# A change to a kernel

A Trainium2 kernel in raw Bass. Each change is traced through the code before it is run; then its result is given, and at the end why.

## The inputs

From the reference program:

~~~python
D_MODEL = 1024
BATCH = 1
SEQ = 512
DEPTH = 2
GRID_W = 64
CTX_LEN = 256
N_MIXERS = 2
N_A_LAYERS = (DEPTH + 1) // 2
N_B_LAYERS = DEPTH // 2
CHUNK = 64
EPS = 1e-6
N_MOD = 6
A_HEADS = 8
A_DK = D_MODEL // 16
A_DV = D_MODEL // 8
A_PROJ = 2 * A_HEADS * A_DK + 2 * A_HEADS * A_DV + 4 * A_HEADS
CONV_W = 5
B_HEADS = 8
B_DK = D_MODEL // B_HEADS
B_DV = D_MODEL // B_HEADS
B_PROJ = 2 * B_HEADS * B_DK + 2 * B_HEADS * B_DV
ROPE_BASE = 10000.0
N_EXPERTS = 16
EXPERT_FF = D_MODEL
CAPACITY_FACTOR = 2
DEPTH_2 = 1
MIX_WIDTH = D_MODEL
DA_HEADS = 4
DA_QK_DIM = 64
DA_V_DIM = 2 * DA_QK_DIM
DA_WIDTH = DA_HEADS * DA_V_DIM
GLA_HEADS = 4
GLA_V_DIM = 64
GLA_K_DIM = GLA_V_DIM // 2
GLA_WIDTH = GLA_HEADS * GLA_V_DIM
GLA_GATE_RANK = 16
GLA_GATE_NORM = 16.0
GLA_CHUNK = 64
POOL_WINDOWS = (2, 4, 8, 16)
POOL_GROUPS = 4
POOL_WIDTH = MIX_WIDTH - DA_WIDTH - GLA_WIDTH
POOL_GROUP_DIM = POOL_WIDTH // POOL_GROUPS
DA_Q_COLS = DA_HEADS * 2 * DA_QK_DIM
DA_V_COLS = DA_WIDTH
def setup_inputs(seed=0):
    out = dict(first_inputs(seed))
    for name, value in second_inputs(seed + 1).items():
        if name != "x":
            out[name + "_2"] = value
    return out
def setup_inputs(seed=0):
    import zlib
    import numpy as np
    out = dict(_drawn_inputs(seed))
    spreads = {}
    factors = {'norm_mix_g': 4.553,
     'norm_ffn_g': 4.888,
     'mlstm_conv_b': 8.0,
     'mlstm_igate_b': 8.0,
     'mlstm_head_norm_g': 5.833,
     'ret_group_norm_g': 8.0,
     'lambda_vecs_2': 5.166,
     'gla_gate_b_2': 5.596}
    for name, (base, spread) in spreads.items():
        noise = np.random.default_rng([zlib.crc32(name.encode()), seed]).standard_normal(out[name].shape)
        drawn = base * np.exp(spread * noise) if base else spread * noise
        out[name] = jnp.asarray(drawn.astype(out[name].dtype))
    for name, factor in factors.items():
        out[name] = (out[name] * factor).astype(out[name].dtype)
    return out
~~~

## The kernel

This version passes the check below. Parts that the changes do not touch are left out, as marked.

~~~python
from contextlib import ExitStack
import numpy as np
import concourse.bass as bass
from concourse import mybir
F32 = mybir.dt.float32
U32 = mybir.dt.uint32
ACT = mybir.ActivationFunctionType
ALU = mybir.AluOpType
AX_X = mybir.AxisListType.X
P = 128
D = 1024
KT = D // P
LAT, CTX = 512, 256
TOK = LAT + CTX
LT, CT = LAT // P, CTX // P
TT = LT + CT
# ... lines 17 to 19 left out
HEADS = 8
A_DK, DV = 64, 128
# ... lines 22 to 83 left out
        self.ones = sb("ones", [P, P])
    def col(self, name, n=0):
        return self.vec[:, VEC_AT[name] + n, :]
# ... lines 87 to 89 left out
def square_sums(ctx, nc, K, name, parts, ready, sq=None, pairs=False):
    if sq is None:
        sq = ctx.enter_context(nc.sbuf_tensor(f"{name}_sq", [P, 2, TOK], F32))
    def squares(act, sig, c=None):
# ... lines 94 to 104 left out
        step = Steps(pool, sig["sq_summed"])
# ... lines 106 to 116 left out
        self.first = [0]
# ... lines 118 to 121 left out
        self.sig = Signals(nc, name)
# ... lines 123 to 133 left out
    def fill(self, sp, free, limit=None):
# ... lines 135 to 148 left out
class Modulations:
    def __init__(self, nc, ctx, K, dram, sig, name, parts):
        sb = lambda n, s: ctx.enter_context(nc.sbuf_tensor(f"{name}_{n}", s, F32))
        pb = lambda n, s: ctx.enter_context(nc.psum_tensor(f"{name}_{n}", s, F32))
        self.K, self.dram, self.sig, self.parts = K, dram, sig, parts
# ... lines 154 to 157 left out
        sig = self.sig
# ... lines 159 to 173 left out
        sig, K = self.sig, self.K
# ... lines 175 to 178 left out
        bias = K.vec[:, at:at + KT, 0].rearrange("p (c b) -> p c b", b=2)
# ... lines 180 to 193 left out
    def __init__(self, nc, ctx, K, dram, sig, name, parts, room=None, blocks=None):
        sb = lambda n, s: ctx.enter_context(nc.sbuf_tensor(f"{name}_{n}", s, F32))
        self.K, self.dram, self.sig, self.parts = K, dram, sig, parts
# ... lines 197 to 199 left out
        self.bank = bank = ctx.enter_context(nc.psum_tensor(f"{name}_ada_ps", [P, 512], F32))
# ... lines 201 to 208 left out
        sig = self.sig
# ... lines 210 to 219 left out
    def turn(self, pe, n):
        pe.wait_ge(self.sig["ada_row"], n + 1)
        for b in range(2):
            mm = pe.transpose(self.ps_t[:, b * P:(b + 1) * P], self.row[:, b * P:(b + 1) * P], self.K.ident[:])
        mm.then_inc(self.sig["ada_turned"], 1)
# ... lines 225 to 230 left out
        self.K, self.dram, self.sig, self.rooms = K, dram, Signals(nc, "late"), (sixth, last)
# ... lines 232 to 240 left out
        sig = self.sig
# ... lines 242 to 256 left out
        K = self.K
        dve.wait_ge(self.sig["turned"], 1)
        turned = self.ps_t.rearrange("p (b c r) -> p c b r", b=2, c=4)
        bias = K.cols("ada_b", KT).rearrange("p (c b) -> p c b", b=2)
# ... lines 261 to 263 left out
def first_stage(nc, K, dram, prefetch):
    sig = Signals(nc, "first")
    with ExitStack() as ctx:
# ... lines 267 to 269 left out
        root = K.total[:, 0:TT, 0]
        halves = ((0, KT // 2), (KT // 2, KT))
        with nc.Block() as block:
# ... lines 273 to 300 left out
            def _(pe):
                pe.wait_ge(sig["ones"], 1)
                for k in range(KT):
                    pe.wait_ge(sig["squared"], k + 1)
                    rows = slice(32 * (k % 4), 32 * (k % 4) + 32)
                    for a, b in BOTH:
                        mm = pe.matmul(ps_q[rows, a:b], K.ones[:, 0:32], K.h[:, k, a:b], start=(k < 4), stop=(k >= 4),
                                       skip_group_check=True)
# ... lines 309 to 324 left out
def dense(nc, K, dram, name, feed, rhs, segments, evacuate, by_token=0, engine="vector", beside=None, limit=None, between=None):
# ... lines 326 to 328 left out
    sig = Signals(nc, name)
# ... lines 330 to 401 left out
def seven(nc, K, dram, name, feed, rhs, sums, evacuate, make=True, by_token=False, mods=(), room=None, on_scalar=None,
# ... lines 403 to 411 left out
    sig = Signals(nc, name)
# ... lines 413 to 428 left out
    with ExitStack() as ctx:
        S = ctx.enter_context(nc.sbuf_tensor(f"{name}_s", [P, 2, 3, hk, width], F32))
        keep = ctx.enter_context(nc.sbuf_tensor(f"{name}_keep", [P, 4, N], F32))
        first, fifth, U, V = (keep[:, n] for n in range(4))
        ps = ctx.enter_context(nc.psum_tensor(f"{name}_ps", [P, 7, 512], F32))
        side = SideModulations(nc, ctx, K, dram, sig, name, mods, room) if mods else None
        bank = lambda c, n: ps[:, 6 if n == 3 else 3 * (c % 2) + n, 0:N]
# ... lines 436 to 439 left out
        with nc.Block() as block:
# ... lines 441 to 460 left out
            def _(pe):
# ... lines 462 to 465 left out
                for c, (g, t) in enumerate(items):
# ... lines 467 to 470 left out
                    for at, p in enumerate(order(c)):
# ... lines 472 to 503 left out
                        for k in range(hk):
# ... lines 505 to 507 left out
                            mm = pe.matmul(bank(c, b), lhs, mov, start=(begin and k == 0), stop=(k == hk - 1),
                                           skip_group_check=True)
# ... lines 510 to 607 left out
def silu_behind(out, width):
    def first(act, n, a, b, psum):
# ... lines 610 to 622 left out
class Norm:
    def __init__(self, K, segments, gain, shift, given=False, late=None):
        self.K, self.segments, self.gain, self.shift, self.given, self.late = K, segments, gain, shift, given, late
        self.tiles = segments[-1][1] // P
    def begin(self, nc, ctx, sig, name, ps, columns):
        self.sig, self.ps, self.columns = sig, ps, columns
        sb = lambda n, s: ctx.enter_context(nc.sbuf_tensor(f"{name}_{n}", s, F32))
        self.root = sb("norm_root", [P, TT])
# ... lines 631 to 634 left out
        K, sig = self.K, self.sig
# ... lines 636 to 645 left out
    def scalar(self, act, meanwhile=None):
        K, sig = self.K, self.sig
        if not self.given:
            act.wait_ge(sig["norm_summed"], 1)
            act.activation(self.root[:, 0:self.tiles], self.columns[:, 0:self.tiles], ACT.Sqrt, bias=K.col("eps"),
                           scale=1.0 / D).then_inc(sig["norm_root"], 1)
# ... lines 652 to 661 left out
    def vector(self, dve):
        K, sig, n = self.K, self.sig, self.tiles
        inverse = K.total[:, 0:n, 0]
        if not self.given:
            inverse = self.root[:, 0:n]
            dve.wait_ge(sig["norm_root"], 1)
            dve.reciprocal(inverse, inverse).then_inc(sig["norm_inverse"], 1)
            dve.wait_ge(sig["norm_inverse"], 1)
        dve.tensor_tensor(self.diag[:, 0:n], K.ident[:].unsqueeze(1).to_broadcast([P, n, P]),
                          inverse.unsqueeze(2).to_broadcast([P, n, P]), ALU.mult).then_inc(sig["norm_diag"], 1)
        dve.wait_ge(sig["norm_spread"], 1)
        for k in range(KT):
# ... lines 674 to 676 left out
            ins.then_inc(sig["scaled" if self.shift else "normed"], 1)
# ... lines 678 to 681 left out
class DoubleNorm:
    def __init__(self, K, once):
        self.K, self.once = K, once
    def begin(self, nc, ctx, sig, name, ps, columns):
        self.sig, self.ps = sig, ps
# ... lines 687 to 689 left out
    def wait(self, eng, k):
        eng.wait_ge(self.sig["normed"], k + 1)
# ... lines 692 to 696 left out
    def scalar(self, act):
        K, sig = self.K, self.sig
        act.wait_ge(sig["norm_mean"], 1)
        act.activation(self.s[:], self.mean[:], ACT.Sqrt, bias=K.col("eps"), scale=1.0 / D).then_inc(sig["norm_root"], 1)
        act.wait_ge(sig["norm_spread"], 2)
        act.activation(self.once[:], self.ps[:, LAT:2 * LAT], ACT.Copy).then_inc(sig["once"], 1)
    def vector(self, dve):
        K, sig = self.K, self.sig
        step = Steps(dve, sig["norm_dve"])
        r = K.total[:, 0:LT, 0]
        spread = lambda col: (K.ident[:].unsqueeze(1).to_broadcast([P, LT, P]), col.unsqueeze(2).to_broadcast([P, LT, P]))
# ... lines 708 to 713 left out
        dve.tensor_tensor(self.diag[:, 0], *spread(self.s[:]), ALU.mult).then_inc(sig["norm_diag"], 1)
        dve.tensor_tensor(self.diag[:, 1], *spread(r), ALU.mult).then_inc(sig["norm_diag"], 1)
        dve.wait_ge(sig["norm_spread"], 1)
        for k in range(KT):
            dve.scalar_tensor_tensor(K.h[:, k, 0:LAT], K.x[:, k, 0:LAT], self.gains[:, k, :], self.ps[:, 0:LAT],
                                     ALU.mult, ALU.mult).then_inc(sig["normed"], 1)
        dve.wait_ge(sig["once"], 1)
def modulated_norm(K, layer, part, segments, given=False, late=None):
# ... lines 722 to 727 left out
def add_gated(K, layer, part):
    def evacuate(dve, step, n, a, b, psum, extra):
        cuts = [a] + [LAT] * (a < LAT < b) + [b]
        for a0, b0 in zip(cuts, cuts[1:]):
            gate = K.mod[:, layer, int(a0 >= LAT), (3 * part + 2) * KT + n, :]
# ... lines 733 to 738 left out
def log_sigmoid_on_vector(dve, steps, sig, key, z, y, s, t, out, scale=1.0):
    steps(dve.scalar_tensor_tensor(y, z, -1.0, z, ALU.mult, ALU.max))
    dve.sem_inc(sig[key + "_abs"], 1)
# ... lines 742 to 752 left out
def log_sigmoid_on_scalar(act, sig, key, y):
    act.wait_ge(sig[key + "_abs"], 1)
    act.activation(y, y, ACT.Exp, scale=-1.0).then_inc(sig[key + "_exp"], 1)
def route(nc, K, dram, layer, nt, streams, router, router_landed, ids, norm, prefetch):
    name = f"route{layer}"
    T = nt * P
    sig = Signals(nc, name)
    with ExitStack() as ctx:
# ... lines 761 to 773 left out
        table = sb("table", [P, 1])
        pb = lambda n, s: ctx.enter_context(nc.psum_tensor(f"{name}_{n}", s, F32))
# ... lines 776 to 884 left out
def experts_stage(nc, K, dram, layer, segments):
    nt = LT if len(segments) == 1 else TT
    both = nt == TT
# ... lines 888 to 904 left out
    with ExitStack() as ctx:
# ... lines 906 to 911 left out
        sig = Signals(nc, name)
# ... lines 913 to 923 left out
        with ExitStack() as sub:
            sbs = lambda n, s: sub.enter_context(nc.sbuf_tensor(f"{name}_{n}", s, F32))
# ... lines 926 to 933 left out
            sq = ring[:, 0:2].rearrange("p s m d -> p (s m d)").rearrange("p (n t) -> p n t", t=LAT)
            table = sbs("table", [P, 1])
# ... lines 936 to 966 left out
            with nc.Block() as block:
# ... lines 968 to 996 left out
                def _(pe):
                    def add_alone(e, batch):
# ... lines 999 to 1001 left out
                        if both:
                            for u in batch:
                                r, dt = units[u]
                                t0, t1, _, _ = streams[r]
                                for tt in range(t0, t1):
                                    pe.matmul(ps[:, room(u), (tt - t0) * P:(tt - t0 + 1) * P],
                                              acc_tok[:, tt, dt * P:(dt + 1) * P], K.ident[:], start=(tt == t0), stop=False,
                                              skip_group_check=True)
# ... lines 1010 to 1022 left out
                    def add_last(batch):
                        for u in batch:
                            if u >= BANKS:
                                pe.wait_ge(sig["summed"], u - BANKS + 1)
                        spread_result(batch, last_y, LAST % 2, bank, True, "turned")
                    def token_sums(batch):
                        for u in batch:
                            r, dt = units[u]
                            t0, t1, _, _ = streams[r]
                            pe.wait_ge(sig["squared"], u + 1)
                            for q in range(t1 - t0):
                                mm = pe.matmul(ps[32 * q:32 * q + 32, 7, r * P:(r + 1) * P], weigh[:, dt],
                                               sq[:, u % 8, q * P:(q + 1) * P], start=(u == 0), stop=(dt == KT - 1),
                                               skip_group_check=True)
# ... lines 1037 to 1084 left out
                def _(act):
                    def gate(e):
                        act.wait_ge(sig["w_used"], used_up(e, GATE))
                        if e >= 1:
                            act.wait_ge(sig["hid"], e)
                        ins = act.activation(silu[:, 0:2].rearrange("p g c -> p (g c)"), lat_ps(GATE), ACT.Silu)
                        if both:
                            ins = act.activation(silu[:, 2], ctx_ps(GATE), ACT.Silu)
                        ins.then_inc(sig["silu"], 1)
# ... lines 1094 to 1106 left out
                    for u, (r, dt) in enumerate(units):
                        t0, t1, _, _ = streams[r]
                        act.wait_ge(sig["summed"], u + 1)
                        if u >= 8:
                            act.wait_ge(sig["sq_summed"], u - 7)
                        act.activation(sq[:, u % 8, 0:span(u)], K.x[:, dt, t0 * P:t1 * P], ACT.Square).then_inc(sig["squared"], 1)
# ... lines 1113 to 1120 left out
                    act.activation(K.total[:, 0:nt, 0], sums_by_token[:, :, 0], ACT.Sqrt, bias=K.col("eps"),
                                   scale=1.0 / D).then_inc(sig["root"], 1)
                @block.vector
                def _(dve):
# ... lines 1125 to 1198 left out
                    for u in range(len(units)):
# ... lines 1200 to 1202 left out
                        add(u, bank(u)).then_inc(sig["summed"], 1)
                    dve.wait_ge(sig["root"], 1)
# ... lines 1205 to 1214 left out
def mlstm_gates(nc, ctx, K, dram, w, landed, gate_rows, gate_tok, v, chunks):
# ... lines 1216 to 1233 left out
    def turn(pe, sig):
        pe.wait_ge(sig["m_exp"], 1)
        for n, u, rows in ((0, 0, gate_rows[:, 0]), (0, 1, gate_rows[:, 2]), (1, 0, weights[:, 1])):
            for tt in range(TT):
                mm = pe.transpose(turned[n][:, u * TT + tt], rows[:, tt * P:(tt + 1) * P], K.ident[0:R, 0:R])
        mm.then_inc(sig["turned"], 1)
# ... lines 1240 to 1246 left out
    def chain(dve, sig):
        step = Steps(dve, sig["dve"])
# ... lines 1249 to 1253 left out
        for kind, (t, bias) in enumerate(((ig, "ig_b"), (fg, "fg_b"))):
# ... lines 1255 to 1281 left out
        dve.sem_inc(sig["rows"], 1)
# ... lines 1283 to 1319 left out
    sig = chunks["sig"]
# ... lines 1321 to 1325 left out
def mlstm_attention(nc, K, dram, qk, v, o, gate_room, gate_tok, room, chunks):
    sig, E, W, decay = (chunks[n] for n in ("sig", "E", "W", "decay"))
# ... lines 1328 to 1331 left out
    with ExitStack() as ctx:
# ... lines 1333 to 1338 left out
        pb = lambda n, s: ctx.enter_context(nc.psum_tensor(f"mlstm_{n}", s, F32))
        ps_s, ps_o, ps_u = pb("pss", [P, 1024]), pb("pso", [P, 4, 512]), pb("psu", [P, 2, 512])
# ... lines 1341 to 1352 left out
        with nc.Block() as block:
# ... lines 1354 to 1370 left out
            def _(pe):
# ... lines 1372 to 1403 left out
                def outs(h, q):
# ... lines 1405 to 1407 left out
                    if n >= 2:
                        pe.wait_ge(sig["normed"], n - 1)
# ... lines 1410 to 1417 left out
                    for b in range(2):
                        t = 2 * q + b
                        for d in range(2):
                            if place[d][t]:
                                mm = pe.matmul(out(n)[:, b, d], W[p % 2][half(h), d, tile(t)],
                                               state[half(h), p % 2, d, place[d][t] - 1], start=False, stop=True,
                                               skip_group_check=True)
# ... lines 1425 to 1450 left out
            def _(act):
                def exps(h, d, tiles):
                    act.wait_ge(sig["masked"], h + 1)
                    for t in tiles:
                        ins = act.activation(E[:, h % 4, d, tile(t)], E[:, h % 4, d, tile(t)], ACT.Exp,
                                             bias=gate_tok[:, t, 32 * d + h:32 * d + h + 1])
                    if d == 1 and t == TT - 1:
                        ins.then_inc(sig["exped"], 1)
                def first(h, q):
# ... lines 1460 to 1463 left out
                    ins.then_inc(sig["first"], 1)
                def squares(h, tiles):
                    act.wait_ge(sig["normed"], unit(h, 3))
                    for t in tiles:
                        if h:
                            act.wait_ge(sig["squared"], TT * (h - 1) + t + 1)
                        act.activation(K.sumsq[:, tile(t)], y[:, h, t], ACT.Square, accum_out=ss[:, h, t:t + 1]
                                       ).then_inc(sig["squared"], 1)
                def root(p):
                    act.wait_ge(sig["squared"], TT * (2 * p + 2))
                    act.activation(ss[:, 2 * p:2 * p + 2], ss[:, 2 * p:2 * p + 2], ACT.Sqrt, bias=K.col("eps"),
                                   scale=1.0 / DV).then_inc(sig["root"], 1)
# ... lines 1476 to 1500 left out
            def _(dve):
                step = Steps(dve, sig["dve"])
                def weigh(h):
# ... lines 1504 to 1510 left out
                    dve.sem_inc(sig["used"], 1)
                def scale_k(p):
# ... lines 1513 to 1521 left out
                    dve.sem_inc(sig["used"], 1)
# ... lines 1523 to 1544 left out
                def invert(h, q):
# ... lines 1546 to 1551 left out
                    dve.reciprocal(rv, rv).then_inc(sig["r"], 1)
                def second(h, q):
                    n = unit(h, q)
                    dve.wait_ge(sig["r"], n + 1)
                    dve.wait_ge(sig["first"], n + 1)
# ... lines 1557 to 1559 left out
                    ins.then_inc(sig["normed"], 1)
                def scale_y(h):
                    if h % 2 == 0:
                        dve.wait_ge(sig["root"], h // 2 + 1)
                        dve.reciprocal(ss[:, h:h + 2], ss[:, h:h + 2]).then_inc(sig["inverted"], 1)
# ... lines 1565 to 1567 left out
                def gate(h):
                    dve.wait_ge(sig["filled"], turn_of[f"y{h}"] + 1)
                    dve.scalar_tensor_tensor(o[:, h], ps_s[:, 0:TOK], K.col("head_norm_g", h), o[:, h], ALU.mult,
                                             ALU.mult).then_inc(sig["used"], 1)
# ... lines 1572 to 1610 left out
def mlstm_layer(nc, K, dram):
    with ExitStack() as ctx:
# ... lines 1613 to 1624 left out
        with ExitStack() as sub:
            sbs = lambda n, s: sub.enter_context(nc.sbuf_tensor(f"mlstm_{n}", s, F32))
# ... lines 1627 to 1629 left out
            def evacuate_o(act, sig, n, ps, done):
                act.activation(o[:, n], ps[:, 0:TOK], ACT.Sigmoid).then_inc(done, 1)
# ... lines 1632 to 1638 left out
        halves = four_sums((K.h[:].rearrange("p k t -> p (k t)"), 4, TOK // 2))
        seven(nc, K, dram, "mout", feed, o, halves, add_gated(K, 0, 0), mods=[(1, 0), (1, 1)],
              beside=sums_beside(ctx, nc, K, "mout", TOK))
        feed.release()
def mlstm_projections(nc, K, dram, feed, qk, v, o, gate_room, gate_w, gate_w_landed):
    with ExitStack() as ctx:
# ... lines 1645 to 1651 left out
        with ExitStack() as early:
            CTX_AT, WIDE = LAT + 4, TOK + 2
            halves = four_sums((o[:].rearrange("p k t -> p (k t)"), 4, TOK // 2))
# ... lines 1655 to 1690 left out
            def silu(act, sig, c, before=1):
                if c >= before:
                    act.wait_ge(sig["conv"], PER_PAIR * (c + 1 - before))
                    for n in (2 * c - 2, 2 * c - 1):
                        act.activation(qk[:, n, 0:TOK], qk[:, n, 0:TOK], ACT.Silu, bias=K.col("conv_b", n))
# ... lines 1696 to 1705 left out
            def evacuate_v(dve, step, tt, c, psum, extra):
                by_head = lambda t: None if t is None else t.rearrange("p (h c) -> p h c", h=2)
                return plus(dve, v[:, tt, 2 * c:2 * c + 2, 0:DV], by_head(psum), by_head(extra))
# ... lines 1709 to 1713 left out
class Rope:
    def __init__(self, nc, ctx, dram, v):
        sb = lambda n, s: ctx.enter_context(nc.sbuf_tensor(f"rope_{n}", s, F32))
        self.dram = dram
# ... lines 1718 to 1725 left out
    def turn(self, dve, sig, x, u):
        step = Steps(dve, sig["rope"], 3 * u)
        wide = lambda t: t[:].unsqueeze(1).to_broadcast([P, 4, LAT])
        xv = x[:, 4 * u:4 * u + 4, 0:LAT]
        dve.wait_ge(sig[f"swapped_{u}"], 64)
        step(dve.tensor_tensor(self.swapped[:, u], self.swapped[:, u], wide(self.sin), ALU.mult))
        step(dve.tensor_tensor(xv, xv, wide(self.cos), ALU.mult))
        step(dve.tensor_tensor(xv, xv, self.swapped[:, u], ALU.add))
# ... lines 1734 to 1739 left out
    def turn_k(self, k):
        def work(dve, sig, c):
            if c in (1, 2):
                dve.wait_ge(sig["rope_tables"], 32)
                self.turn(dve, sig, k, c - 1)
        return work
    def load_q(self, q):
        def work(pool, sig):
            self.swap(pool, sig, q)
            pool.wait_ge(sig["means"], 1)
            for tt in range(TT):
                pool.tensor_tensor(self.by_head[:, tt], self.by_head[:, tt],
                                   self.mean[:, tt].unsqueeze(2).to_broadcast([P, HEADS, DV]), ALU.subtract)
        return work
    def turn_q(self, q):
        def work(dve, sig, c):
            if c == 0:
                dve.tensor_reduce(self.mean[:], self.by_head, AX_X, ALU.add).then_inc(sig["added"], 1)
                dve.wait_ge(sig["added"], 1)
                dve.tensor_scalar(self.mean[:], self.mean[:], 1.0 / DV, None, ALU.mult).then_inc(sig["means"], 1)
            elif c < 3:
                self.turn(dve, sig, q, c - 1)
        return work
def retention_layer(nc, K, dram):
    SCALE = DV ** -0.5
    NL, NC = 7 * P, 5 * P
    with ExitStack() as ctx:
# ... lines 1767 to 1769 left out
        k = sb("k", [P, HEADS, TOK])
# ... lines 1771 to 1774 left out
        halves = four_sums((flat(q), 2, TOK // 2), (flat(g), 2, TOK // 2))
# ... lines 1776 to 1781 left out
        with ExitStack() as sub:
            rope = Rope(nc, sub, dram, v)
            seven(nc, K, dram, "rq", feed, latents, tails(K), add_into(q), after=rope.turn_k(k),
                  beside={"gpsimd": rope.load_k(k)})
            first, others = silu_behind(g, LAT)
            seven(nc, K, dram, "rg", feed, latents, tails(K), add_into(g), make=False, on_scalar=first, after=rope.turn_q(q),
                  beside={"gpsimd": rope.load_q(q), "scalar": others}, limit=feed.first[4] + 2)
        sig = Signals(nc, "ret")
        with ExitStack() as sub:
            sbs = lambda n, s: sub.enter_context(nc.sbuf_tensor(f"reta_{n}", s, F32))
            idle = feed.slots[:, 2:4].rearrange("p s n -> p (s n)")
            tables, at = [], 0
            for width in (NL, NL, NL, NC, NC):
                tables.append(idle[:, at:at + width])
                at += width
            later, sooner, once, ctx_f, ctx_b = tables
            logg, la, lb, lc = (sbs(n, [P, 16]) for n in ("logg", "la", "lb", "lc"))
# ... lines 1799 to 1805 stand in the diff
            side = SideModulations(nc, sub, K, dram, sig, "ret", [(1, 2), (1, 3), (1, 4), (1, 5)],
                                   blocks=K.x[:, :, LAT:TOK].rearrange("p (q c) n -> p q c n", q=2))
            with nc.Block() as block:
                @block.sync
# ... lines 1810 to 1815 stand in the diff
                def _(pe):
                    def mix(h):
                        pe.wait_ge(sig["weighted"], TT * (h + 1))
                        if h >= 2:
                            pe.wait_ge(sig["copied"], h - 1)
                        for j in range(TT):
# ... lines 1822 to 1837 stand in the diff
                                pe.wait_ge(sig["weighted"], u - 3)
# ... lines 1839 to 1851 stand in the diff
                    act.wait_ge(sig["tables"], 80)
# ... lines 1853 to 1866 stand in the diff
                        act.activation(lat_w[:], later, ACT.Copy, scale=logg[:, h:h + 1]).then_inc(sig["lat_later"], 1)
                        act.wait_ge(sig["lat_log"], h + 1)
                        act.activation(lat_w[:], lat_w[:], ACT.Exp).then_inc(sig["lat_exp"], 1)
# ... lines 1870 to 1882 stand in the diff
                    log_sigmoid_on_vector(dve, step, sig, "g", K.cols("decay_logit", 16), la[:], lb[:], lc[:], logg[:])
                    dve.sem_inc(sig["logg"], 1)
                    dve.wait_ge(sig["tables"], 80)
                    def gate(h):
                        dve.wait_ge(sig["squared"], h + 1)
                        step(dve.scalar_tensor_tensor(y[:, h], ps_y[:, h % 2], K.col("ret_gn_g", h), g[:, h], ALU.mult,
# ... lines 1889 to 1898 stand in the diff
                                                      ALU.mult, ALU.add))
                        dve.sem_inc(sig["lat_log"], 1)
                        dve.wait_ge(sig["lat_exp"], h + 1)
                        step(dve.tensor_tensor(lat_w[:], lat_w[:], once, ALU.mult))
                        dve.wait_ge(sig["ctx_exp"], h + 1)
                        step(dve.tensor_tensor(ctx_w[:], ctx_w[:], ctx_x[:], ALU.add))
                        if h >= 2:
                            dve.wait_ge(sig["mixed"], h - 1)
                        for j in range(TT):
                            dve.wait_ge(sig["scores"], h * TT + j + 1)
                            w = lat_w[:, (3 - j) * P:(3 - j) * P + LAT] if j < LT else ctx_w[:, (5 - j) * P:(5 - j) * P + LAT]
                            dve.scalar_tensor_tensor(prob[:, h % 2, j], ps_s[:, (h * TT + j) % 4], SCALE, w, ALU.mult,
                                                     ALU.mult).then_inc(sig["weighted"], 1)
# ... lines 1912 to 1927 stand in the diff
        feed.release()
def hybrid_tables(nc, ctx, dram, mixed):
    sb = lambda n, s: ctx.enter_context(nc.sbuf_tensor(f"hyt_{n}", s, F32))
    NB = 5 * P
    T = {"w_lr": sb("w_lr", [P, KT, 32]), "gla_gate_w": sb("gate_w", [P, P]), "keep": sb("keep", [P, LAT]),
         "causal": sb("causal", [P, P]), "heads": sb("heads", [P, GLA_HEADS * GLA_DV]), "reverse": sb("reverse", [P, P]),
         "spread": sb("spread", [P, 4, 32]), "back": sb("back", [P, 3, P]), "rel_bias": sb("rel", [32, DA_HEADS])}
    T["pool_w"] = sb("pool_w", [P, 2, P])
    flat = mixed[:].rearrange("p k t -> p (k t)")
    T["bucket"], T["never"], T["by_dist"] = flat[0:32, 0:NB], flat[0:DA_HEADS, NB:2 * NB], flat[0:DA_HEADS, 2 * NB:3 * NB]
    T["slanted"] = mixed[:, 4:8]
    def load(pool, sig):
        for n in ("w_lr", "bucket", "rel_bias", "never", "gla_gate_w", "spread", "back", "reverse", "keep", "causal", "heads"):
            dst = T[n] if n in ("bucket", "never") else T[n][:]
            pool.dma_start(dst, dram[n]).then_inc(sig["tables"], 16)
        pool.memset(T["pool_w"][:], 0.0).then_inc(sig["pool_clear"], 1)
        pool.wait_ge(sig["pool_clear"], 1)
        for g in range(4):
            rows = slice(64 * (g % 2), 64 * (g % 2) + 64)
# ... lines 1947 to 1950 left out
def hybrid_mixers(nc, K, dram, feed, f, v, mixed, T, sig):
    H, C, PAD = DA_HEADS, GLA_CHUNK, 16
# ... lines 1953 to 1955 left out
    with ExitStack() as ctx:
        sb = lambda n, s: ctx.enter_context(nc.sbuf_tensor(f"hym_{n}", s, F32))
        bias = sb("bias", [P, H, LAT])
        s, wt, diag = sb("s", [P, 3, 2, LAT]), sb("wt", [P, 2, LT, P]), sb("diag", [P, 2, 2, P])
        top, total, inverse = sb("top", [P, 2, 2]), sb("total", [P, 2, 2]), sb("inverse", [P, 2, 2])
        lam, lam2, prod, minus = sb("lam", [P, 2]), sb("lam2", [P, 1]), sb("prod", [P, 2, DA_QK]), sb("minus", [P, P])
        gain, rq, root = sb("gain", [P, 1]), sb("rq", [P, 4 * H, 2]), sb("root", [P, LAT])
# ... lines 1963 to 1971 left out
        share = K.h[:, 0:4, LAT:TOK]
        halves = lambda t: t.rearrange("p (a n) -> p a n", a=2)
        head_sq = lambda h: K.x[:, 2 * h:2 * h + 2, LAT:TOK]
        gla_sq = (to_end, b)
        qk_sq = lambda u: s[:, u // 2, u % 2] if u < 6 else bias[:, u - 6]
        by_chunk = lambda t: t[:].rearrange("p (n c) -> p n c", c=C)
        group = lambda h: slice(32 * h, 32 * h + 32)
        with nc.Block() as block:
            @block.sync
            def _(sp):
# ... lines 1982 to 1988 left out
                for c in range(3):
                    if feed.asked < feed.first[-1]:
# ... lines 1991 to 1993 left out
            def _(pe):
# ... lines 1995 to 2005 left out
                def spread_k(h):
                    if h >= 2:
                        pe.wait_ge(sig["k_scaled"], h - 1)
                    pe.matmul(ps[:, 2 + h % 2], T["back"][group(h), 2], root[group(h)], start=True,
                              stop=True).then_inc(sig["k_spread"], 1)
                def reverse_bias(h):
                    pe.wait_ge(sig[f"slanted_{h}"], 16)
                    if h >= 2:
                        pe.wait_ge(sig["bias"], h - 1)
                    pe.matmul(ps[:, 4 + h % 2], T["reverse"][:], T["slanted"][:, h], start=True,
                              stop=True).then_inc(sig["reversed"], 1)
                def scores(u):
# ... lines 2018 to 2020 left out
                    for m in range(2):
                        rows = slice(DA_QK * m, DA_QK * (m + 1))
                        pe.matmul(ps[:, 2 + 2 * (u % 2) + m, 0:(i + 1) * P], f[rows, h, i * P:(i + 1) * P],
                                  f[rows, H + h, 0:(i + 1) * P], start=True, stop=True).then_inc(sig["scores"], 1)
                def turn(u):
                    h, i = units[u]
                    pe.wait_ge(sig["diag"], 2 * (u + 1))
                    if u >= 1:
                        pe.wait_ge(sig["turned_out"], u)
                    for j in range(i + 1):
                        for m in range(2):
                            mm = pe.matmul(ps[:, 6, j * P:(j + 1) * P], s[:, u % 3, m, j * P:(j + 1) * P], diag[:, u % 2, m],
                                           start=(m == 0), stop=(m == 1))
                    mm.then_inc(sig["turned"], 1)
                def mix(u):
                    h, i = units[u]
                    pe.wait_ge(sig["turned_out"], u + 1)
                    pe.wait_ge(sig["v"], LT * (h // 2 + 1))
                    if u % LT == 0 and h >= 1:
                        pe.wait_ge(sig["out"], h)
                    to = ps[:, 7, i * P:(i + 1) * P] if u < NUM - 1 else ps[:, 2, 0:P]
                    for j in range(i + 1):
                        mm = pe.matmul(to, v[:, j, h * P:(h + 1) * P], wt[:, u % 2, j], start=(j == 0), stop=(j == i))
                    mm.then_inc(sig["mixed"], 1)
# ... lines 2045 to 2050 left out
                def linear_scores(h):
# ... lines 2052 to 2055 left out
                    rows = slice(GLA_DK * h, GLA_DK * (h + 1))
# ... lines 2057 to 2060 left out
                def outer(n):
# ... lines 2062 to 2065 left out
                    rows = slice(C * (n % 2), C * (n % 2 + 1))
# ... lines 2067 to 2075 left out
                def linear_mix(pair):
# ... lines 2077 to 2079 left out
                    for t in range(LT):
                        for n in (2 * t, 2 * t + 1):
                            pe.matmul(to[:, n * C:(n + 1) * C], state(n)[:, pair * P:(pair + 1) * P],
                                      q_dec[:, n * C:(n + 1) * C], start=(n % 2 == 0), stop=False, skip_group_check=True)
                        for h in (2 * pair, 2 * pair + 1):
                            rows = slice(GLA_DV * (h % 2), GLA_DV * (h % 2 + 1))
                            mm = pe.matmul(to[rows, t * P:(t + 1) * P], v[:, t, H * P + h * GLA_DV:H * P + (h + 1) * GLA_DV],
                                           att[:, h, t * P:(t + 1) * P], start=False, stop=True, skip_group_check=True)
                    mm.then_inc(sig["linear_mixed"], 1)
                def sum_first():
                    pe.wait_ge(sig["head_squared"], H - 1)
                    pe.wait_ge(sig["linear_squared"], 2)
                    for h in range(H - 1):
                        mm = pe.matmul(ps[group(h), 1], T["spread"][:, 2], head_sq(h), start=True, stop=(h == 2),
                                       skip_group_check=True)
                    for n in range(2):
                        mm = pe.matmul(ps[group(n), 1], T["spread"][:, 3], gla_sq[n][:], start=False, stop=True,
                                       skip_group_check=True)
# ... lines 2098 to 2105 left out
                def sum_last(part):
                    pe.wait_ge(sig["head_squared"], H + part)
                    a, e = ((P, LAT), (0, P))[part]
                    sq = head_sq(H - 1)
                    for c in range(2):
                        a0, e0 = max(a, 256 * c), min(e, 256 * c + 256)
                        if a0 < e0:
                            mm = pe.matmul(ps[group(H - 1), (3, 5)[part], a0:e0], T["spread"][:, 2],
                                           sq[:, c, a0 - 256 * c:e0 - 256 * c], start=(c == a // 256), stop=True,
                                           skip_group_check=True)
# ... lines 2116 to 2131 left out
                for u in range(2 * H):
                    h = u % H
                    pe.wait_ge(sig["qk_squared"], u + 1)
                    mm = pe.matmul(ps[group(h), 6], T["spread"][:, u // H], qk_sq(u), start=(u < H), stop=(u >= H),
                                   skip_group_check=True)
# ... lines 2137 to 2156 left out
                pe.wait_ge(sig["bias"], H)
# ... lines 2158 to 2205 left out
            def _(act):
# ... lines 2207 to 2211 left out
                def keep_bias(h):
                    act.wait_ge(sig["reversed"], h + 1)
                    act.activation(bias[:, h], ps[:, 4 + h % 2], ACT.Copy).then_inc(sig["bias"], 1)
                def make_diag(u):
                    act.wait_ge(sig["inverse"], u + 1)
                    for m in range(2):
                        act.activation(diag[:, u % 2, m], (K.ident, minus)[m][:], ACT.Copy,
                                       scale=inverse[:, u % 2, m:m + 1]).then_inc(sig["diag"], 1)
# ... lines 2220 to 2233 left out
                def keep_head(h):
# ... lines 2235 to 2237 left out
                    act.activation(head_sq(h), halves(mixed[:, h]), ACT.Square).then_inc(sig["head_squared"], 1)
# ... lines 2239 to 2249 left out
                def keep_pool(t):
                    act.wait_ge(sig["pool_product"], t + 1)
                    act.activation(mixed[:, 6 + t], ps[:, (t + 1) % 2], ACT.Copy,
                                   scale=K.col("pool_scale", t)).then_inc(sig["pool_out"], 1)
                def keep_linear(pair):
# ... lines 2255 to 2257 left out
                    act.activation(gla_sq[pair][:], mixed[:, 4 + pair], ACT.Square).then_inc(sig["linear_squared"], 1)
                for u in range(2 * H):
                    act.activation(qk_sq(u), f[:, u], ACT.Square).then_inc(sig["qk_squared"], 1)
# ... lines 2261 to 2263 left out
                act.activation(root[:], ps[:, 6], ACT.Sqrt, bias=K.col("eps")).then_inc(sig["qk_root"], 1)
                keep_v(1)
                act.wait_ge(sig["z_abs"], 1)
                act.activation(ya[:], ya[:], ACT.Exp, scale=-1.0).then_inc(sig["z_exp"], 1)
# ... lines 2268 to 2275 left out
                for u in range(NUM):
# ... lines 2277 to 2302 left out
                    if u == 14:
                        act.wait_ge(sig["first_summed"], 1)
                        act.activation(root[0:96], ps[0:96, 1], ACT.Sqrt, bias=K.col("eps")[0:96]).then_inc(sig["first_root"], 1)
# ... lines 2306 to 2309 left out
                for part, (a, e) in enumerate(((P, LAT), (0, P))):
                    act.wait_ge(sig["last_summed"], part + 1)
                    act.activation(last_root[group(H - 1), a:e], ps[group(H - 1), (3, 5)[part], a:e], ACT.Sqrt,
                                   bias=K.col("eps")[group(H - 1)]).then_inc(sig["last_root"], 1)
            @block.vector
            def _(dve):
# ... lines 2316 to 2362 left out
                dve.tensor_tensor(gain[:], K.col("q_norm_g"), K.col("k_norm_g"), ALU.mult).then_inc(sig["gain"], 1)
                dve.tensor_scalar(K.col("subln_g"), K.col("subln_g"), 1.0 - LAM_INIT, None, ALU.mult).then_inc(sig["gain"], 1)
# ... lines 2365 to 2373 left out
                dve.reciprocal(root[:], root[:]).then_inc(sig["qk_inverse"], 1)
# ... lines 2375 to 2386 left out
                dve.wait_ge(sig["bias"], H)
                for u, (h, i) in enumerate(units):
# ... lines 2389 to 2391 left out
                    for m in range(2):
                        dve.wait_ge(sig["scores"], 2 * u + m + 1)
                        dve.scalar_tensor_tensor(s[:, u % 3, m, 0:n], ps[:, 2 + 2 * (u % 2) + m, 0:n], rq[:, i * H + h, m:m + 1],
                                                 bias[:, h, n0:n0 + n], ALU.mult, ALU.add).then_inc(sig["biased"], 1)
                    if u >= 1:
                        dve.wait_ge(sig["exp"], 2 * u)
                        dve.reciprocal(inverse[:, (u - 1) % 2], total[:, (u - 1) % 2]).then_inc(sig["inverse"], 1)
# ... lines 2399 to 2421 left out
                    elif u == 10:
                        grow(7)
                        dve.sem_inc(sig["states"], 1)
# ... lines 2425 to 2431 left out
                dve.reciprocal(inverse[:, (NUM - 1) % 2], total[:, (NUM - 1) % 2]).then_inc(sig["inverse"], 1)
                dve.wait_ge(sig["first_root"], 1)
                dve.reciprocal(root[0:96], root[0:96]).then_inc(sig["first_inverse"], 1)
# ... lines 2435 to 2437 left out
                for part, (a, e) in enumerate(((P, LAT), (0, P))):
                    dve.wait_ge(sig["last_root"], part + 1)
                    r = last_root[group(H - 1), a:e]
                    dve.reciprocal(r, r).then_inc(sig["last_inverse"], 1)
# ... lines 2442 to 2448 left out
            def _(pool):
# ... lines 2450 to 2469 left out
                pool.sem_inc(sig["pooled"], 1)
        feed.done()
def hybrid_block(nc, K, dram, out):
# ... lines 2473 to 2484 left out
        sig = Signals(nc, "hym")
# ... lines 2486 to 2497 left out
    with ExitStack() as ctx:
        feed = Feed(nc, ctx, "feed_f", [(dram["ffn_gate"], KT, CHUNK_COLS), (dram["ffn_up"], KT, CHUNK_COLS),
                                        (dram["ffn_down"], FT, P)])
        ff = ctx.enter_context(nc.sbuf_tensor("ff", [P, FT, LAT], F32))
        product = ctx.enter_context(nc.sbuf_tensor("ff_product", [P, 4, LAT // 2], F32))
        first, others = silu_behind(ff, LAT)
# ... lines 2504 to 2529 left out
        K = Kept(nc, ctx)
# ... lines 2531 to 2536 left out
def constants():
# ... lines 2538 to 2573 left out
    spread = np.zeros((P, 4, 32), f)
    back = np.zeros((P, 3, P), f)
    spread[p, 0, upper] = spread[p, 1, 2 + upper] = spread[p, 3, 1 + upper] = 1.0 / 64
# ... lines 2577 to 2646 left out
def kernel(**inputs):
# ... lines 2648 to 2651 left out
    dram = {n: nc.dram_tensor(f"in_{n}", v.shape, F32, kind="ExternalInput").ap() for n, v in arrays.items()}
    for layer in range(DEPTH):
        for n in ("h_rows", "acc") if layer == 0 else ("h_rows",):
            dram[f"{n}{layer}"] = nc.dram_tensor(f"{n}{layer}", (4 * (TOK if layer == 0 else LAT), D // 4), F32).ap()
# ... lines 2656 to 2663 left out
~~~

## The check

Each version is built for the chip and then run in the instruction-level simulator with its race detector on. The run must end, and the outputs must be finite and agree with the reference within bounds. A version can fail by a data race, a semaphore race, a deadlock, NaN or inf, wrong values, a read of memory that it has not written, or a refusal by the build. The simulator fills memory that was never written with NaN and refuses most reads of bytes that still belong to an earlier tile.

## Change 1, to the kernel above

~~~diff
--- before.py
+++ after.py
@@ -1799,7 +1799,11 @@
             lat_w, ctx_w = sbs("lat_w", [P, NL]), sbs("ctx_w", [P, NC])
             ctx_x = sbs("ctx_x", [P, NC])
             prob = sbs("prob", [P, 2, TT, LAT])
-            sq, rstd = sbs("sq", [P, LAT]), sbs("rstd", [P, LAT])
+            rstd = sbs("rstd", [P, LAT])
+            sq = lambda h: K.h[:, 2 * (h % 4):2 * (h % 4) + 2, LAT:TOK]
+            means, back, table = sbs("means", [P, 4, 32]), sbs("back", [P, 3, P]), sbs("table", [P, 1])
+            group = lambda h: slice(32 * (h % 4), 32 * (h % 4) + 32)
+            HALVES = ((0, LAT // 2), (LAT // 2, LAT))
             ps_s = sub.enter_context(nc.psum_tensor("ret_pss", [P, 4, 512], F32))
             ps_y = sub.enter_context(nc.psum_tensor("ret_psy", [P, 2, 512], F32))
             ps_n = sub.enter_context(nc.psum_tensor("ret_psn", [P, 512], F32))
@@ -1810,6 +1814,8 @@
                 def _(sp):
                     for t, n in ((later, "later"), (sooner, "sooner"), (once, "once"), (ctx_f, "ctx_f"), (ctx_b, "ctx_b")):
                         sp.dma_start(t, dram[n]).then_inc(sig["tables"], 16)
+                    for t, n in ((means, "spread"), (back, "back")):
+                        sp.dma_start(t[:], dram[n]).then_inc(sig["norm_tables"], 16)
                     for m in range(2 * HEADS):
                         side.load(sp, m)
                 @block.tensor
@@ -1822,16 +1828,24 @@
                             mm = pe.matmul(ps_y[:, h % 2], v[:, j, h * DV:(h + 1) * DV], prob[:, h % 2, j],
                                            start=(j == 0), stop=(j == TT - 1))
                         mm.then_inc(sig["mixed"], 1)
-                    def sum_squares(h):
-                        pe.wait_ge(sig["squared"], h + 1)
+                    def sum_squares(first):
+                        pe.wait_ge(sig["norm_tables"], 32)
+                        pe.wait_ge(sig["squared"], first + 4)
+                        if first:
+                            pe.wait_ge(sig["normed"], 4)
+                        for h in range(4):
+                            mm = pe.matmul(ps_n[group(h)], means[:, 2], sq(h), start=True, stop=True, skip_group_check=True)
+                        mm.then_inc(sig["summed"], 1)
+                    def spread(h):
+                        pe.wait_ge(sig["inverse"], 1)
                         if h >= 1:
-                            pe.wait_ge(sig["root"], h)
-                        pe.matmul(ps_n[:], K.ones[:], sq[:], start=True, stop=True).then_inc(sig["summed"], 1)
+                            pe.wait_ge(sig["normed"], h)
+                        pe.matmul(ps_n[:], back[group(h), 0], rstd[group(h)], start=True, stop=True).then_inc(sig["spread"], 1)
                     for h in range(HEADS):
-                        if h >= 2:
-                            if h % 2 == 0:
-                                side.turn(pe, h // 2 - 1)
-                            sum_squares(h - 2)
+                        if h >= 2 and h % 2 == 0:
+                            side.turn(pe, h // 2 - 1)
+                        if h == 5:
+                            sum_squares(0)
                         for j in range(TT):
                             u = h * TT + j
                             if u >= 4:
@@ -1839,13 +1853,21 @@
                             pe.matmul(ps_s[:, u % 4], k[:, h, j * P:(j + 1) * P], q[:, h], start=True,
                                       stop=True).then_inc(sig["scores"], 1)
                         side.piece(pe, 2 * h)
+                        if h >= 6:
+                            spread(2 * h - 12)
                         if h >= 1:
                             mix(h - 1)
+                        if h >= 6:
+                            spread(2 * h - 11)
                         side.piece(pe, 2 * h + 1)
-                    sum_squares(HEADS - 2)
+                    mix(HEADS - 1)
                     side.turn(pe, HEADS // 2 - 1)
-                    mix(HEADS - 1)
-                    sum_squares(HEADS - 1)
+                    sum_squares(4)
+                    for n, (a, b) in enumerate(HALVES):
+                        pe.wait_ge(sig["inverse"], 2 + n)
+                        for h in range(4):
+                            pe.matmul(ps_s[:, h, a:b], back[group(h), 0], rstd[group(h), a:b], start=(n == 0), stop=True,
+                                      skip_group_check=True).then_inc(sig["spread"], 1)
                 @block.scalar
                 def _(act):
                     log_sigmoid_on_scalar(act, sig, "g", la[:])
@@ -1853,14 +1875,12 @@
                     act.wait_ge(sig["logg"], 1)
                     def square(h):
                         act.wait_ge(sig["mixed"], h + 1)
-                        if h >= 1:
-                            act.wait_ge(sig["summed"], h)
-                        act.activation(sq[:], ps_y[:, h % 2], ACT.Square).then_inc(sig["squared"], 1)
-                    def root(h):
-                        act.wait_ge(sig["summed"], h + 1)
-                        if h >= 1:
-                            act.wait_ge(sig["normed"], h)
-                        act.activation(rstd[:], ps_n[:], ACT.Sqrt, bias=K.col("eps"), scale=1.0 / DV).then_inc(sig["root"], 1)
+                        if h >= 4:
+                            act.wait_ge(sig["summed"], 1)
+                        act.activation(sq(h), ps_y[:, h % 2].rearrange("p (a n) -> p a n", a=2), ACT.Square).then_inc(sig["squared"], 1)
+                    def root(n):
+                        act.wait_ge(sig["summed"], n + 1)
+                        act.activation(rstd[:], ps_n[:], ACT.Sqrt, bias=K.col("eps")).then_inc(sig["root"], 1)
                     for h in range(HEADS):
                         if h >= 1:
                             act.wait_ge(sig["weighted"], TT * h)
@@ -1870,13 +1890,13 @@
                         act.activation(ctx_w[:], ctx_f, ACT.Exp, scale=logg[:, h:h + 1])
                         act.activation(ctx_x[:], ctx_b, ACT.Exp,
                                        scale=logg[:, HEADS + h:HEADS + h + 1]).then_inc(sig["ctx_exp"], 1)
-                        if h >= 2:
-                            root(h - 2)
+                        if h == 5:
+                            root(0)
                         if h >= 1:
                             square(h - 1)
-                    root(HEADS - 2)
+                    act.activation(table[:], K.col("eps"), ACT.Sqrt)
                     square(HEADS - 1)
-                    root(HEADS - 1)
+                    root(1)
                 @block.vector
                 def _(dve):
                     step = Steps(dve, sig["dve"])
@@ -1889,10 +1909,8 @@
                                                       ALU.mult))
                         dve.sem_inc(sig["copied"], 1)
                     def normalise(h):
-                        dve.wait_ge(sig["root"], h + 1)
-                        step(dve.reciprocal(rstd[:], rstd[:]))
-                        step(dve.tensor_tensor(y[:, h], y[:, h], rstd[:], ALU.mult))
-                        dve.sem_inc(sig["normed"], 1)
+                        dve.wait_ge(sig["spread"], h + 1)
+                        dve.tensor_tensor(y[:, h], y[:, h], ps_n[:], ALU.mult).then_inc(sig["normed"], 1)
                     for h in range(HEADS):
                         dve.wait_ge(sig["lat_later"], h + 1)
                         step(dve.scalar_tensor_tensor(lat_w[:], sooner, logg[:, HEADS + h:HEADS + h + 1], lat_w[:],
@@ -1912,16 +1930,26 @@
                             if j == 2 and h >= 2 and h % 2 == 0:
                                 side.finish(dve, h // 2 - 1)
                         dve.wait_ge(sig["weighted"], TT * (h + 1))
-                        if h >= 2:
-                            normalise(h - 2)
+                        if h >= 6:
+                            normalise(2 * h - 12)
                         if h >= 1:
                             gate(h - 1)
+                        if h == 5:
+                            dve.wait_ge(sig["root"], 1)
+                            dve.reciprocal(rstd[:], rstd[:]).then_inc(sig["inverse"], 1)
+                        if h >= 6:
+                            normalise(2 * h - 11)
                         if h % 2:
                             side.keep_row(dve, h // 2)
+                    gate(HEADS - 1)
                     side.finish(dve, HEADS // 2 - 1)
-                    normalise(HEADS - 2)
-                    gate(HEADS - 1)
-                    normalise(HEADS - 1)
+                    dve.wait_ge(sig["root"], 2)
+                    for a, b in HALVES:
+                        dve.reciprocal(rstd[:, a:b], rstd[:, a:b]).then_inc(sig["inverse"], 1)
+                    for n, (a, b) in enumerate(HALVES):
+                        dve.wait_ge(sig["spread"], 4 * n + 8)
+                        for h in range(4):
+                            dve.tensor_tensor(y[:, 4 + h, a:b], y[:, 4 + h, a:b], ps_s[:, h, a:b], ALU.mult)
         sig.release()
         seven(nc, K, dram, "rout", feed, y, four_sums((flat(k), 4, LAT // 2)), add_gated(K, 1, 0),
               beside=sums_beside(ctx, nc, K, "rout", LAT))
~~~

### Trace

1. The diff, hunk by hunk.
   - Allocations: `sq` [P, LAT] becomes a lambda over `K.h[:, 2*(h%4):2*(h%4)+2, LAT:TOK]`. `means`, `back`, `table`, `group` and `HALVES` = (0,256), (256,512) are new.
   - Sync: two more loads, on `norm_tables`.
   - Tensor: `sum_squares(first)` handles four heads in `ps_n`. `spread(h)` is new. The tail writes `ps_s` in two halves.
   - Scalar: `square` uses four buffers, `root(n)` runs twice without a scale, and a dummy Sqrt writes `table`.
   - Vector: `normalise` multiplies by `ps_n`. A reciprocal raises `inverse` at h=5. The tail has two half reciprocals, then eight multiplies out of `ps_s`.

2. Do the new buffers fit, and who fills them? `sq` gave back 2048 bytes per partition. `means` takes 4·32·4 = 512, `back` 3·128·4 = 1536 and `table` 4 before any padding, so growth is tiny. The loads read `dram["spread"]` and `dram["back"]`, whose arrays `constants` builds as (P,4,32) and (P,3,P). Two loads of 16 each meet `pe.wait_ge(sig["norm_tables"], 32)` only when both have landed, and that wait comes before the first use of either. The fill of column 2 of `spread` and row 0 of `back` is in left-out lines. The printed hybrid code uses `T["spread"][:, 2]` for head squares, followed by a Sqrt with eps and no scale, as `root(n)` does. Closed as far as the printed lines go.

3. Is `K.h[..., LAT:TOK]` free? The block's main printed uses are `k`, `q`, `v`, `g`, `y`, the feed's idle slots and `K.x[:, :, LAT:TOK]` for the side blocks. None is `K.h`. `sq(h)` takes slices 0:2, 2:4, 4:6, 6:8, each 2·256 = 512 values, matching `ps_y[:, h % 2]` rearranged to (2,256). The buffer repeats at h=4, where `act.wait_ge(sig["summed"], 1)` holds ACT until the four matmuls of batch 0 have read. Closed.

4. First batch. PE at h=5 waits `squared` ≥ 4. `square(3)` runs in ACT's trip h=4, after `mix(3)` in PE's trip h=4, so no cycle. The four matmuls write quadrants 0, 32, 64 and 96 of `ps_n`, each with `start=True`. The Trainium skill's PSUM page limits the clear to the bank and the quadrants written, so the four groups do not disturb one another. All 128 partitions are written before `root(0)` reads them.

5. Middle trips. At DVE h=5, `gate(4)` then `root` ≥ 1, then the reciprocal raises `inverse` to 1. At PE h=6, `spread(0)` waits on it, which also orders its overwrite of `ps_n` after `root(0)` read that bank. `spread` is 1, DVE `normalise(0)` gives `normed` 1, and `spread(1)` waits for 1. Could `gate(5)` between the two normalises deadlock? It needs `square(5)`, hence `mix(5)`, which PE issues between `spread(0)` and `spread(1)`. `mix(5)` needs `copied` 4, given by `gate(3)` at DVE h=4. At h=7 the same pattern gives `spread` 4 and `normed` 4. Closed.

6. Entry to the tail. PE `mix(7)` waits `weighted` 48 and `copied` 6 (`gate(5)`). `side.turn(3)` waits for the row kept at DVE h=7, after `normalise(3)`. DVE then runs `gate(7)`, needing `square(7)` and `mix(7)`, and that precedes the turn on PE, so moving `gate` before `finish` makes no cycle. `sum_squares(4)` waits `squared` 8 and `normed` 4, so `ps_n` has been read by all four multiplies. `root(1)` waits `summed` 2; the PE matmuls of `spread(3)` precede that increment, and the skill states matmuls complete in program order, so overwriting `rstd` is ordered.

7. Is `ps_s` free for the tail? Its last score tile is u=47, and the multiply that reads it raises `weighted` to 48, which `mix(7)` already waited for. Each `ps_s[:, h]` is 512 fp32 = 2 KiB, one bank per h. Half 0 has `start=True`, clearing the bits of the bank; half 1 has `start=False` into columns 256:512 with clear bits, so it overwrites. The values are right.
   The K=32 matmuls of successive h use different row tiles but different banks, so two row tiles do not meet in one bank within a half.

8. Counts in the tail. DVE raises `inverse` to 2 then 3. PE half 0 raises `spread` from 4 to 8 and half 1 to 12. DVE waits `4 * n + 8`, which is 8 and 12. The counts are right, with no deadlock and no ambiguous semaphore.

9. Who orders DVE's reads of half 0 against PE's writes of half 1? PE's only wait before half 1 is `pe.wait_ge(sig["inverse"], 2 + n)` with n=1, value 3. That is raised by the second reciprocal, which DVE issues before any of the eight multiplies. DVE at n=0 waits `spread` ≥ 8, then reads `ps_s[:, 0, 0:256]`, `ps_s[:, 1, 0:256]` and so on. At that point PE may be issuing `pe.matmul(ps_s[:, 0, 256:512], ...)`, `ps_s[:, 1, 256:512]`, and so on.
   Columns 0:256 and 256:512 of one h lie in the same 2 KiB bank, on all 128 partitions, so every quadrant is shared. The multiplies raise no semaphore that PE waits on. The pair "DVE read of bank h, half 0" and "PE write of bank h, half 1" is unordered for each h.

10. Does disjoint column range excuse it? The skill's PSUM page says it does not: a TensorE write and a VectorE access to one bank and quadrant at once collide even on disjoint columns, with an error and wrong reads, so the guard must be by bank. The printed hybrid tail, also in two parts, uses `ps[group(H - 1), (3, 5)[part], a:e]`, separate banks for its parts; here both halves of a head share one.
    The overlap is likely in time too: the second reciprocal runs while half 0 is being multiplied out by PE, so both sides become ready close together.

11. Remaining places. `act.activation(table[:], K.col("eps"), ACT.Sqrt)` writes a private tile. `ps_n` in `root(1)` is written next by nobody. The final `y` writes are DVE in-place, each on its own slice, after `gate(7)`; `gate` uses `step`, whose body is left out.

12. Weighing. Waits, counts, start flags and buffer reuse close. The one open pair is PE's half-1 matmuls against DVE's half-0 reads in the four `ps_s` banks, with no line between them. The forecast is a PSUM bank conflict between TensorE and VectorE in the tail, reported as a race.

Verdict before the run: it fails with a data race (chance of passing: 10 in 100).

### Result

The version failed with a data race.

~~~text
PsumBankConflict: PSUM bank conflict (core 0): PE WRITE(ret_pss) and the earlier DVE READ(ret_pss) both use PSUM bank 0, partitions 0-31, and nothing orders them: the earlier instruction is DVE instruction #1092 and engine PE is only synchronized with DVE instructions through #1091.
Prior Instruction I-12453 : DVE TensorTensor wait:S[ret_spread]>=8 out=[dt.float32@h_feat_set+3072:[[6144, 128], [1, 256]]] in=[dt.float32@h_feat_set+3072:[[6144, 128], [1, 256]], dt.float32@ret_pss_set:[[2048, 128], [1, 256]]] op=AluOpType.mult 
Current Instruction I-12074 :  PE Matmult wait:S[ret_inverse]>=3 out=[dt.float32@ret_pss_set+256:[[2048, 128], [1, 256]]] in=[dt.float32@reta_rstd_set+256:[[512, 32], [1, 256]], dt.float32@reta_back_set:[[384, 32], [1, 128]]] start_tensor_calc=False stop_tensor_calc=True tile_size=(32, 128) tile_position=(0, 0)  update:S[ret_spread]++1
~~~

## Trying a fix

Step 9 found it: DVE #1092 is the n=0, h=0 multiply reading `ps_s[:, 0, 0:256]`; PE's half-1 write at +256, bank 0, knows DVE only through #1091, the second half reciprocal, via `ret_inverse` >= 3. Each half-1 matmul must wait for that head's half-0 multiply.

~~~diff
--- before.py
+++ after.py
@@ -1867,4 +1867,6 @@
                         pe.wait_ge(sig["inverse"], 2 + n)
                         for h in range(4):
+                            if n:
+                                pe.wait_ge(sig["normed"], 5 + h)
                             pe.matmul(ps_s[:, h, a:b], back[group(h), 0], rstd[group(h), a:b], start=(n == 0), stop=True,
                                       skip_group_check=True).then_inc(sig["spread"], 1)
@@ -1950,5 +1952,6 @@
                         dve.wait_ge(sig["spread"], 4 * n + 8)
                         for h in range(4):
-                            dve.tensor_tensor(y[:, 4 + h, a:b], y[:, 4 + h, a:b], ps_s[:, h, a:b], ALU.mult)
+                            dve.tensor_tensor(y[:, 4 + h, a:b], y[:, 4 + h, a:b], ps_s[:, h, a:b],
+                                              ALU.mult).then_inc(sig["normed"], 1)
         sig.release()
         seven(nc, K, dram, "rout", feed, y, four_sums((flat(k), 4, LAT // 2)), add_gated(K, 1, 0),
~~~

`normed` stands at 4 before the tail, so the half-0 multiplies raise it to 5 through 8, matching `5 + h` for all four banks. They need only `spread` 8 from half 0, so no cycle forms; half 1 still gives 12. The extra increments come after the earlier `normed` waits and no buffer grows. The remaining risk is a second fault hidden behind this one, such as a use of `K.h` in left-out lines; it weighs little. Chance of passing: 88 in 100.

The patched version passed the check.

The run confirms that the half-0 and half-1 accesses are now ordered; no chip ran the patched version. The patch cures the fault: `normed` 5 to 8 orders just the conflicting pairs. It gives up the overlap of half 0's multiply with half 1's matmul within a head, while different heads may still overlap. While both halves of a head share one bank, this wait or another order between the two accesses is needed; separate banks for the two halves, as in `(3, 5)[part]`, would also keep them apart. No other printed place needs mending.

## Why change 1 failed

The deciding rule is on the Trainium skill's PSUM page and in the message: accesses of two engines are kept apart by bank and quadrant, not by address. Before the change, `pe.wait_ge(sig["weighted"], u - 3)` held each reuse of a `ps_s` bank behind DVE's read, and a wait on `root` held each reuse of `ps_n` behind ACT's. Whether the two tail accesses overlap in time on a chip is not run.

The trace in hindsight. The forecast was right, by the right cause, and steps 9 and 10 decided it. Recounted for the failing version: `spread` is 4 before the tail, then 8 and 12; `inverse` is 1, 2, 3; `weighted` reaches 48; all agree. One sentence of step 3 most likely does not hold: it says that none of the printed uses is `K.h`. The message places the multiply's output `y[:, 4, 0:256]` at `h_feat_set+3072` with a row of 6144, which is 4·768 into a row of 8·768. So `y` is a view with a head step of TOK in a tensor shaped like `K.h`, and by its name `h_feat` most likely `K.h` itself; the line that defines `y` is left out. The step's conclusion still stands, since the printed tail uses `y` in columns 0:LAT and `sq` takes columns LAT:TOK. Step 2 rested on left-out lines of `constants`, and step 11 on the left-out body of `Steps`. The patched version keeps the tables, the `K.h` buffers, the first batch and the two halves with their start flags, so its pass supports the conclusions of steps 2 to 8 in the simulator. "likely in time" in step 10 is a guess about the chip that no run tested.

To carry over. When a PSUM hand-off is split into column parts to overlap two engines, check that the writer's wait for the next part follows the reader's accesses to the same bank and quadrant, since disjoint columns do not separate them.
